# A change to a kernel

A Trainium2 kernel in raw Bass. Each change is traced through the code before it is run; then its result is given, and at the end why.

## The inputs

From the reference program:

~~~python
D_MODEL = 1024
BATCH = 1
SEQ = 256
DEPTH = 2
HEAD_DIM = 64
BLOCK = 128
A_HEADS = 8
A_KV_HEADS = 2
WINDOW = 128
B_HEADS = 8
FOX_BIAS_INIT = 3.0
C_HEADS = 8
IDX_HEADS = 4
IDX_DIM = 64
DSA_TOPK_MAX = 256
D_HEADS = 8
MLA_Q_RANK = 256
MLA_KV_RANK = 128
MLA_NOPE = 64
MLA_ROPE = 32
MLA_V = 64
ROPE_THETA = 10000.0
N_EXPERTS = 16
N_GROUPS = 4
EXPERTS_PER_GROUP = N_EXPERTS // N_GROUPS
TOPK_GROUPS = 1
TOPK_EXPERTS = 2
D_FF_EXPERT = 512
LN_EPS = 1e-5
RMS_EPS = 1e-6
ALPHA = (2 * DEPTH) ** 0.25
BETA = (8 * DEPTH) ** -0.25
N_EVEN = (DEPTH + 1) // 2
N_ODD = DEPTH // 2
MIX_WIDTH = A_HEADS * HEAD_DIM + B_HEADS * HEAD_DIM
EVEN_SIZES = (A_HEADS * HEAD_DIM, A_KV_HEADS * HEAD_DIM, A_KV_HEADS * HEAD_DIM,
              B_HEADS * HEAD_DIM, B_HEADS * HEAD_DIM, B_HEADS * HEAD_DIM, B_HEADS)
EVEN_VALUE_SLOTS = (2, 5)
ODD_VALUE_SLOTS = (2,)
N_SUB = 3
HALF_STEP = 0.5
D_FF = 2816
CONV_WIDTH = 4
EPS = 1e-6
LRU_WIDTH = D_MODEL
LRU_HEADS = 8
LRU_C = 8.0
def setup_inputs(seed=0):
    out = dict(first_inputs(seed))
    for name, value in second_inputs(seed + 1).items():
        if name != "x":
            out[name + "_2"] = value
    return out
def setup_inputs(seed=0):
    import zlib
    import numpy as np
    out = dict(_drawn_inputs(seed))
    spreads = {}
    factors = {'even_b_f': 40.008,
     'even_sinks': 2.713,
     'odd_q_norm': 8.0,
     'odd_kv_norm': 8.0,
     'lru_ba_2': 8.0,
     'lru_bx_2': 8.0,
     'ssd_conv_b_2': 3.327,
     'ssd_d_2': 3.231,
     'mlstm_conv_b_2': 2.97,
     'mlstm_norm_g_2': 2.886,
     'mlstm_skip_2': 4.309}
    for name, (base, spread) in spreads.items():
        noise = np.random.default_rng([zlib.crc32(name.encode()), seed]).standard_normal(out[name].shape)
        drawn = base * np.exp(spread * noise) if base else spread * noise
        out[name] = jnp.asarray(drawn.astype(out[name].dtype))
    for name, factor in factors.items():
        out[name] = (out[name] * factor).astype(out[name].dtype)
    return out
~~~

## The kernel

This version passes the check below. Parts that the changes do not touch are left out, as marked.

~~~python
from contextlib import ExitStack
import numpy as np
import concourse.bass as bass
from concourse import mybir
ALU = mybir.AluOpType
ACT = mybir.ActivationFunctionType
F32 = mybir.dt.float32
F32R = mybir.dt.float32r
AX = mybir.AxisListType
P = 128
T = 256
TT = T // P
D = 1024
KD = D // P
# ... lines 15 to 21 left out
NE, DFE = 16, 512
# ... lines 23 to 26 left out
AW = D
MOD_TURNS = {"moe0": 0, "moe1": 3, "ffn00": 6, "ffn01": 10, "ffn10": 14}
MOD_SUBS = {"moe1": (0,), "ffn00": (1, 2), "ffn01": (3,), "ffn10": (4,), "mlstm": (5,)}
LAST_TURN = {"moe0": 2, "moe1": 5, "ffn00": 9, "ffn01": 13, "ffn10": 17}
DENSE = 4
PACK = 8
# ... lines 33 to 38 stand in the diff
    return [m for m, x in enumerate(MOD_POINTS) if x == (i, at)]
N_UNIT = 2 * DENSE + NE - DENSE
def moe_pieces():
# ... lines 42 to 49 left out
PIECE_AT = {x: p for p, x in enumerate(MOE_PIECES)}
# ... lines 51 to 56 left out
PC = 256
# ... lines 58 to 65 left out
        self.name, self.kind, self.n, self.u, self.cb, self.ub, self.v2, self.me = name, kind, n, u, cb, ub, v2, me
# ... lines 67 to 69 left out
        self.pieces, self.used, self.n_proj, self.before = [], [], 0, None
# ... lines 71 to 137 left out
def make_plan(a):
    items, plan = [], []
    def project(r, w, spans=None, pc=PC):
        src = w.rearrange("(k p) n -> p k n", p=P)
        for lo, hi in spans or [(lo, min(lo + PW, w.shape[1])) for lo in range(0, w.shape[1], PW)]:
# ... lines 143 to 145 left out
        r.n_proj = len(r.pieces)
    def by_tile(r):
# ... lines 148 to 150 left out
        for p in range(4, r.n_proj):
            q = p + 1 if r.quarter[p] is None else p
            r.after_tile.setdefault(r.frees[q], []).append(p)
        r.frees += [whole[-3], whole[-1]]
    def output(r, w):
        src = w.rearrange("(k p) n -> p k n", p=P)
        for k in range(0, w.shape[0] // P, 4):
            r.pieces += [(len(items), D, k2, D, 2) for k2 in (0, 2)]
            items.append([(a0 * D, (a1 - a0, D), src[:, k + a0:k + a1, :]) for a0, a1 in ((0, 2), (2, 3), (3, 4))])
    u = chunks = units = v2 = moes = steps = splits = norms = used = pieces = 0
    for name in STAGES:
        r = Stage(name=name, kind=name.rstrip("01"), n=len(items), u=u, cb=chunks, ub=units, v2=v2, me=moes)
        r.wb, r.pb, r.sb = used, pieces, splits
# ... lines 164 to 197 stand in the diff
                used += 1
                r.forget_used = used
            used += -(-r.pieces[p][3] // P) if name in ("hyb", "mlstm") and p < r.n_proj else 1
            r.used.append(used)
# ... lines 202 to 207 left out
        plan.append(r)
    work = [r for r in plan if r.kind != "mod"]
    for r, after in zip(work, work[1:]):
        after.before = r
    for r, after in zip(plan, plan[1:]):
        r.scaled_by_pool = r.kind in ("even", "moe", "odd") and after.kind in ("even", "moe", "odd")
    return items, plan, v2
def program(nc, a, out):
    items, plan, v2_end = make_plan(a)
    with ExitStack() as ctx:
        sems = {}
        def S(name):
            if name not in sems:
                sems[name] = ctx.enter_context(nc.semaphore(name))
            return sems[name]
        def sb(name, shape, dt=F32):
# ... lines 224 to 227 left out
        XT = sb("XT", [P, KD, T])
# ... lines 229 to 246 left out
        WGH, WGL = (sb(n, [P, 2, 2 * KD * P], F32R) for n in ("WGH", "WGL"))
        WTH, WTL = (sb(n, [P, KD * 16], F32R) for n in ("WTH", "WTL"))
        XTB = sb("XTB", [P, 2, KD, T], F32R)
        XTH, XTL = XTB[:, 0, :, :], XTB[:, 1, :, :]
        with nc.sbuf_tensor("AR", [P, NAR], F32) as AR:
            pass
        WDH, WDL = (sb(n, [P, 2, D], F32R) for n in ("WDH", "WDL"))
        W3H, W3L = (sb(n, [P, PIECE], F32R) for n in ("W3H", "W3L"))
        HTH, HTL = (sb(n, [P, 2, 512], F32R) for n in ("HTH", "HTL"))
# ... lines 256 to 260 left out
        PS = ctx.enter_context(nc.psum_tensor("PS", [P, 8, 512], F32))
# ... lines 262 to 346 left out
        ZH = carve(4096, 8, T)
# ... lines 348 to 365 left out
        ZM = carve(4144, 16, T)
# ... lines 367 to 375 left out
        SPX = [XN[0:4, 1, i * T:(i + 1) * T] for i in range(4)] + [EM[0:4, 0:T], PM[0:4, 0:T]]
# ... lines 377 to 416 left out
        TILE_OF = {r.name: [(p, j) for p in range(r.n_proj) for j in range(-(-r.pieces[p][3] // P))]
# ... lines 418 to 435 left out
        def piece(r, p):
            n, width, c, w, k = r.pieces[p]
            b = (p + len(r.pieces)) % 2
            if k == KD:
                raw = ring[:, n % SLOTS, 0:KD * width].rearrange("p (k w) -> p k w", k=KD)[:, :, c:c + w]
            else:
                raw = ring[:, n % SLOTS, 0:4 * D].rearrange("p (k w) -> p k w", k=4)[:, c:c + k, :]
            if not r.quarter or p >= r.n_proj:
                flats = [W[:, b, :] for W in (WGH, WGL)]
            elif r.quarter[p] is None:
                flats = [WTH, WTL]
            else:
                half, at = r.quarter[p] // 2, r.quarter[p] % 2 * KD * P
                flats = [W[:, half, at:at + KD * P] for W in (WGH, WGL)]
            hi, lo = (W[:, 0:k * w].rearrange("p (k w) -> p k w", k=k) for W in flats)
            return raw, hi, lo
# ... lines 452 to 456 left out
        def expert_piece(r, p):
            s = p % 6
            raw = ring[:, (r.n + s // 3) % SLOTS, (s % 3) * PIECE:(s % 3 + 1) * PIECE]
            hi, lo = ((WGH[:, 0, :], WGL[:, 0, :]), (WGH[:, 1, :], WGL[:, 1, :]),
# ... lines 461 to 481 left out
        def packed_pair(i):
            x0 = ((i - PACK) // 2 % 2) * P
            src = PS[:, 6:8, :].rearrange("p b (k e s) -> p e (b k) s", k=4, e=2)
# ... lines 485 to 488 left out
        def _(sp):
# ... lines 490 to 505 left out
            def experts(r):
# ... lines 507 to 510 left out
                for p, (i, what, h) in enumerate(MOE_PIECES):
# ... lines 512 to 520 left out
                    if what == "down":
                        src = w_down[e].rearrange("a (c p) n -> p (a c) n", p=P)[:, 2 * h:2 * h + 2, :]
                    else:
                        src = (w_up if what == "up" else w_gate)[e].rearrange("a (k p) n -> p (a k) n", p=P)
                        src = src[:, 4 * h:4 * h + 4, :]
# ... lines 526 to 558 left out
        def _(pool):
            def ld(dst, src, name):
                pool.dma_start(dst, src, allow_slow_non_contiguous=True).then_inc(S(name), 16)
# ... lines 562 to 568 left out
            for name, (at, n) in ROWS.items():
                shape = a[name].shape
                names = "abcde"[:len(shape)]
                src = a[name].rearrange(f"{' '.join(names)} -> ({' '.join(names)})").rearrange("(r c) -> r c", c=P)
# ... lines 573 to 617 left out
            for n, r in enumerate(plan):
# ... lines 619 to 624 left out
                if r.name == "odd":
                    if r.n:
                        pool.wait_ge(S("w_used"), r.wb)
                    ld(WUQ, a["odd_w_uq"][0].rearrange("(k p) n -> p k n", p=P), "late_load")
                    ld(WUKV, a["odd_w_ukv"][0], "late_load")
                if r.name == "hyb":
                    if r.n:
                        pool.wait_ge(S("w_used"), r.wb)
# ... lines 633 to 644 left out
                if r.scaled_by_pool:
                    pool.wait_ge(S("ln_load"), 32 * (r.ln + 1))
                    pool.wait_ge(S("xt_ps"), 4 * (plan[n + 1].u + 1))
# ... lines 648 to 654 stand in the diff
                    pool.wait_ge(S("scaled"), TT * (r.ln + 1))
                    for t in range(TT):
# ... lines 657 to 668 left out
                if r.name == "mlstm":
                    pool.wait_ge(S("w_used"), r.wb)
                    pool.wait_ge(S("xt_ps"), 4 * (r.u + 1))
                    pool.wait_ge(S("later_load"), 16 * N_LATER)
                    for h in range(4):
                        if h == 2:
                            pool.wait_ge(S("row_ps"), r.v2 + 1)
# ... lines 676 to 684 left out
            if FINAL:
                if plan[-1].ln:
                    pool.wait_ge(S("x_ready"), plan[-1].ln)
# ... lines 688 to 691 left out
        def _(pe):
# ... lines 693 to 700 left out
            def trn(u, src):
                if u == 0:
                    pe.wait_ge(S("con_load"), 16)
                for t in range(TT):
                    pe.wait_ge(S(f"xn{t}"), u + 1)
                    for j in range(4):
                        for i in range(2):
                            ins = nc.tensor.transpose(PS[:, 4 + j, i * T + t * P:i * T + (t + 1) * P],
                                                      src[:, t, (2 * j + i) * P:(2 * j + i + 1) * P], ID)
                        if t == TT - 1:
                            ins.then_inc(S("xt_ps"), 1)
            def keep_warm(bank, n):
                for _ in range(n):
# ... lines 714 to 720 stand in the diff
                _, hi, lo = piece(r, p)
                last = p == len(r.pieces) - 1
                by_k = [(k, t) for k in range(2) for t in range(TT)]
                for k, t in sorted(by_k, key=lambda x: x[1]) if last else by_k:
                    if last and k == 0 and t == 1:
                        ins.then_inc(S("y0"), 1)
                    for q, (x_, w_) in enumerate(((XTH, hi), (XTH, lo), (XTL, hi))):
                        for h in range(2):
                            ins = mm(PSY[:, t, 512 * h:512 * h + 512], x_[:, k0 + k, t * P:(t + 1) * P],
                                     w_[:, k, 512 * h:512 * h + 512], start=p == r.n_proj and k == 0 and q == 0,
                                     stop=last and k == 1 and q == 2, skip_group_check=True)
                ins.then_inc(S("w_used"), 1)
            def project(r, evac):
                for p in range(r.n_proj):
                    w, i, c0 = r.pieces[p][3], p // 3, PC * (p % 3)
# ... lines 736 to 740 left out
                        pe.wait_ge(S("forget"), 1)
                    if c0 == 0 and i >= 2:
# ... lines 743 to 757 stand in the diff
                if j == 0:
                    pe.wait_ge(S("piece_lo"), r.pb + p + 1)
                if f >= banks:
# ... lines 761 to 768 stand in the diff
                ins.then_inc(S("w_used"), 1)
            def attention(r, units):
                groups = GROUPS[r.name]
                first = {i: g for g, (_, i) in enumerate(groups)}
# ... lines 773 to 835 left out
            def forget_gates(r):
# ... lines 837 to 840 left out
                ins.then_inc(S("w_used"), 1)
            def even(r):
                trn(r.u, X)
                pe.wait_ge(S("xt"), 8 * (r.u + 1))
# ... lines 845 to 849 left out
                pe.wait_ge(S("xt"), 8 * (r.u + 2))
                out_rows(r)
            def odd(r):
                trn(r.u, X)
                pe.wait_ge(S("xt"), 8 * (r.u + 1))
# ... lines 855 to 898 left out
                pe.wait_ge(S("xt"), 8 * (r.u + 2))
                out_rows(r)
            def hidden_layer(r, beside):
                turn = MOD_TURNS.get(r.name)
                def gate_up(j):
                    pe.wait_ge(S("lo_gu"), r.cb + j + 1)
# ... lines 905 to 918 stand in the diff
                    pe.wait_ge(S("hidden"), r.cb + j + 1)
                def rows(j, t, terms):
                    last = not exists(r, j, 1)
                    b = j % 2
                    for q in terms:
                        h_, w_ = ((HTH, WDH), (HTH, WDL), (HTL, WDH))[q]
                        for h in range(2):
                            ins = mm(PSY[:, t, 512 * h:512 * h + 512], h_[:, b, t * P:(t + 1) * P],
                                     w_[:, b, 512 * h:512 * h + 512], start=j == 0 and q == 0,
                                     stop=last and q == 2, skip_group_check=True)
                    return ins
                def down(j):
                    ready(j)
                    rows(j, 0, (0, 1, 2))
                    rows(j, 1, (0, 1, 2)).then_inc(S("w_used"), 1)
                def last_downs(j):
# ... lines 935 to 939 left out
                    rows(j, 1, (1, 2)).then_inc(S("w_used"), 1)
                    rows(j + 1, 1, (0, 1, 2)).then_inc(S("w_used"), 1)
                gate_up(0)
                beside()
                for j in range(CH * r.items):
                    if exists(r, j, 1):
                        gate_up(j + 1)
                    if turn is not None and j % 5 == 4 and j < 15:
                        if j == 4:
                            pe.wait_ge(S("row"), r.v2 + 1)
# ... lines 950 to 971 left out
            def gate_row(r):
                pe.wait_ge(S("diag"), r.v2 + 1)
                for j in range(2):
                    ins = mm(PS[:, 6 + j, :], ONES[:, 0:P],
                             DG[:, 4 * j:4 * j + 4, :].rearrange("p k d -> p (k d)"), start=True, stop=True)
                ins.then_inc(S("row_ps"), 1)
            def moe(r):
                base, units, picks = N_PIECE * r.me, N_UNIT * r.me, (NE - DENSE) * r.me
# ... lines 980 to 1013 left out
                def up_all(i, halves=(0, 1)):
                    for h in halves:
# ... lines 1016 to 1022 stand in the diff
                                pe.wait_ge(S("mod_out"), turn + 1)
                            ins = expand(6 + t if i else 2 + t, i, t, h, w)
# ... lines 1025 to 1027 left out
                def gate_all(i, h):
                    w = weights(i, "gate", h)
                    if h == 0:
                        if i:
                            pe.wait_ge(S("m_htl"), units + unit(i - 1, 1) + 1)
# ... lines 1033 to 1045 left out
                def gate_picked(i):
                    for h in range(2):
                        w = weights(i, "gate", h)
                        if h == 0 and i <= PACK:
                            pe.wait_ge(S("m_htl"), units + unit(i - 1, 1 if i == DENSE else 0) + 1)
                        if h == 0 and i > PACK:
                            pe.wait_ge(S("m_h"), units + unit(i - 1) + 1)
                        ins = expand(4, i, 0, h, w) if i < PACK else expand_packed(4, i, h, w)
                        ins.then_inc(S("m_used"), 1)
                def turned(i, t=0):
                    u = unit(i, t)
                    pe.wait_ge(S("m_h"), units + u + 1)
# ... lines 1058 to 1060 left out
                def down_all(i, halves=(0, 1)):
                    if i == 0:
                        pe.wait_ge(S("m_route"), 5 * r.me + 2)
                    for h in halves:
                        w = weights(i, "down", h)
                        for t in range(TT):
                            u = unit(i, t)
                            pe.wait_ge(S("m_htl"), units + u + 1)
                            for c in range(2):
                                lhs = slice((2 * h + c) * P, (2 * h + c + 1) * P)
                                for q, (h_, m) in enumerate(((HTH, 0), (HTH, 1), (HTL, 0))):
                                    for n in range(2):
                                        ins = mm(PSY[:, t, 512 * n:512 * n + 512], h_[:, u % 2, lhs],
                                                 w[m][:, c, 512 * n:512 * n + 512],
                                                 start=i == 0 and h == 0 and c == 0 and q == 0, stop=False,
                                                 skip_group_check=True)
                        ins.then_inc(S("m_used"), 1)
                def down_picked(i, h):
                    u = unit(i)
                    if h == 0:
                        pe.wait_ge(S("m_htl"), units + u + 1)
# ... lines 1082 to 1094 left out
                def down_last():
                    u = unit(NE - 1)
                    pe.wait_ge(S("m_htl"), units + u + 1)
# ... lines 1098 to 1107 left out
                def scattered_last():
# ... lines 1109 to 1118 left out
                    ins.then_inc(S("w_used"), 1)
                def gathered(i):
                    pe.wait_ge(S("m_pick"), picks + pair(i)[-1] - DENSE + 1)
                    if i == DENSE:
                        pe.wait_ge(S("x_ready"), r.ln)
                        pe.wait_ge(S("m_h"), units + unit(i - 1, 1) + 1)
# ... lines 1125 to 1132 left out
                def marks(i):
                    if i < DENSE:
                        pe.wait_ge(S("m_htl"), units + unit(i, 1) + 1)
                    elif i < PACK:
                        pe.wait_ge(S("m_h"), units + unit(i) + 1)
# ... lines 1138 to 1150 left out
                def scattered(i):
                    pe.wait_ge(S("m_s"), marked(r, i))
                    pe.wait_ge(S("m_yl"), sums + i - DENSE + 1)
                    for t in range(TT):
                        for y_ in (YH, YL):
                            for n in range(2):
                                ins = mm(PSY[:, t, 512 * n:512 * n + 512], SEL[:, i % 2, t * P:(t + 1) * P],
                                         y_[:, 512 * n:512 * n + 512], start=False, stop=False,
                                         skip_group_check=True)
                    ins.then_inc(S("m_sc"), 1)
                def slot(i):
                    if i == 2:
                        pe.wait_ge(S("m_htl"), units + unit(i - 1) + 1)
# ... lines 1164 to 1179 left out
                for k in range(KD):
                    pe.wait_ge(S("xt"), 8 * r.u + k + 1)
# ... lines 1182 to 1228 left out
            def ffn(r):
                trn(r.u, XN)
                hidden_layer(r, lambda: gate_row(r))
            def mod(r):
# ... lines 1233 to 1242 stand in the diff
                        pe.wait_ge(S("row"), r.v2 + 1)
                    if LRU_AT <= f < LRU_AT + 8:
# ... lines 1245 to 1254 left out
                for m, src in enumerate((AC, DTR)):
                    for t in range(TT):
                        ins = nc.tensor.transpose(PS[:, 1, 32 * m + 16 * t:32 * m + 16 * t + 16],
                                                  src[0:16, t * P:(t + 1) * P], ID[0:16, 0:16])
# ... lines 1259 to 1294 left out
                def squares(g):
                    pe.wait_ge(S("sq"), g + 1)
                    for j in range(4):
# ... lines 1298 to 1304 stand in the diff
                        squares(0)
                        lru_out(2)
# ... lines 1307 to 1316 left out
            def mlstm(r):
                trn(r.u, XN)
                def gates_add(k, src):
# ... lines 1320 to 1329 stand in the diff
                    if 4 <= f < 20:
                        pe.wait_ge(S("tile_out"), EV_BASE["mlstm"] + f - 3)
# ... lines 1332 to 1376 left out
                def values(h):
                    pe.wait_ge(S("pm"), h + 1)
                    pe.wait_ge(S("v2"), 2 * (h + 1))
                    for t in range(TT):
                        for s in range(t + 1):
                            c0 = s * T if t == s else P
                            ins = mm(PS[:, 4, MW + t:MW + t + 1], PM[:, c0:c0 + P], ONES[:, 0:1],
                                     start=s == 0, stop=s == t)
                    for t in range(TT):
                        for s in range(t + 1):
                            c0 = s * T if t == s else P
                            ins = mm(PS[:, 6 + t, :], PM[:, c0:c0 + P], VM[:, s, :], start=s == 0, stop=s == t)
                    ins.then_inc(S("num_ps"), 1)
                def normed(h):
                    pe.wait_ge(S("hn"), h + 1)
                    pe.wait_ge(S("v2"), 2 * min(h + 2, 4))
# ... lines 1393 to 1401 left out
                    scores(h + 1)
                    normed(h)
# ... lines 1404 to 1410 stand in the diff
                out_rows(r, 1)
            if plan[0].kind != "even":
                columns()
            for r in plan:
# ... lines 1415 to 1438 left out
        def _(act):
# ... lines 1440 to 1468 left out
            def trn_out(r, u, mod=False, norm=False):
                for k in range(KD):
                    act.wait_ge(S("xt_ps"), 4 * u + k // 2 + 1)
                    src = PS[:, 4 + k // 2, (k % 2) * T:(k % 2 + 1) * T]
                    if mod:
                        i = r.layer * 3 + r.sub
                        f(XT[:, k, :], src, ACT.Identity, scale=MODA[:, i, k:k + 1],
                          bias=MOD[:, r.layer, r.sub * 24 + k:r.sub * 24 + k + 1]).then_inc(S("xt"), 1)
                    elif norm and r is not plan[0]:
                        n = {"moe0": 0, "odd": 1, "moe1": 2}[r.name] * KD + k
                        f(XT[:, k, :], src, ACT.Identity, scale=col("ln_g", n), bias=col("ln_b", n))\
                            .then_inc(S("xt"), 1)
                    else:
                        f(XT[:, k, :], src, ACT.Copy).then_inc(S("xt"), 1)
            def squares(r):
                root_of_squares()
            def high(r, p):
# ... lines 1486 to 1489 left out
                if r.quarter and p < r.n_proj + 2:
                    if r.frees[p] is not None:
                        act.wait_ge(S("w_used"), r.used[r.frees[p]])
                    elif r.quarter[p] is not None:
                        act.wait_ge(S("gate_up"), r.cb - 1 + r.quarter[p] // 2)
                elif p >= 2:
                    act.wait_ge(S("w_used"), r.used[p - 2])
# ... lines 1497 to 1500 left out
                raw, hi, _ = piece(r, p)
                f(hi, raw, ACT.Copy).then_inc(S("piece_hi"), 1)
# ... lines 1503 to 1511 left out
            def gate_row_out(r):
                act.wait_ge(S("row_ps"), r.v2 + 1)
# ... lines 1514 to 1632 left out
            def mod_load(r, m):
# ... lines 1634 to 1639 left out
                src = a["ada_w_2"][turn // 9, k * P:(k + 1) * P, AW * (turn % 9):AW * (turn % 9 + 1)]
                act.dma_start(ADW[:, q % 2, :], src).then_inc(S(f"mod_land{q % 2}"), 16)
            def expert_high(r, p):
# ... lines 1643 to 1650 left out
                elif r.before:
                    act.wait_ge(S("w_used"), r.before.used[p - 2])
                raw, hi, _ = expert_piece(r, p)
                f(hi, raw, ACT.Copy).then_inc(S("m_hi"), 1)
            def split_high(r, j, gate_up):
                s, b = (r.n + j // CH) % SLOTS, j % 2
                gu, dn = raw_slot(r, j)
                if gate_up:
# ... lines 1659 to 1665 left out
                    elif r.before:
                        act.wait_ge(S("w_used"), r.before.used[j - 2])
                    f(WGH[:, b, :].rearrange("p (k f) -> p k f", f=P), gu, ACT.Copy).then_inc(S("hi_gu"), 1)
                else:
                    act.wait_ge(S(f"w_land{s}"), LANDS[r.n + j // CH])
                    if j >= 2:
                        act.wait_ge(S("w_used"), r.wb + j - 1)
                    f(WDH[:, b, :], dn, ACT.Copy).then_inc(S("hi_dn"), 1)
            def hidden_start(r):
                split_high(r, 1, True)
                if r.wb:
                    act.wait_ge(S("w_used"), r.wb)
# ... lines 1678 to 1703 left out
            def moe(r):
                base, units, picks = N_PIECE * r.me, N_UNIT * r.me, (NE - DENSE) * r.me
# ... lines 1706 to 1712 left out
                def silu(i, t=0):
                    u = unit(i, t)
                    act.wait_ge(S("m_used"), base + PIECE_AT[i, "gate", 1] + 1)
                    if u >= 2:
                        act.wait_ge(S("m_h"), units + u - 1)
                    f(SGM[:, u % 2, :], PS[:, 4 + t, :], ACT.Silu).then_inc(S("m_unit"), 1)
                def hidden_high(i, t=0):
                    u = unit(i, t)
                    act.wait_ge(S("m_tr"), units + u + 1)
                    f(HTH[:, u % 2, :], PS[:, 4 + t, :], ACT.Copy).then_inc(S("m_unit"), 1)
                def picked_high(i):
                    x0 = (i % 2) * P
                    act.wait_ge(S("m_xg"), picks + pair(i)[-1] - DENSE + 1)
                    if i >= PACK:
                        src, hi, _ = packed_pair(i)
                        f(hi, src, ACT.Copy).then_inc(S("m_xgh"), 2)
# ... lines 1729 to 1751 left out
                def packed_silu(i):
                    act.wait_ge(S("m_tr"), units + unit(i) + 1)
                    f(SGT, PS[:, 4, T:2 * T], ACT.Silu).then_inc(S("m_unit"), 1)
                def packed_high(i):
                    act.wait_ge(S("m_h"), units + unit(i) + 1)
# ... lines 1757 to 1763 left out
                act.wait_ge(S("w_used"), r.wb)
# ... lines 1765 to 1767 left out
                mod_load(r, 1)
                expert_high(r, 2)
# ... lines 1770 to 1776 stand in the diff
                    f(CACT, col("c_2", 0, KD), ACT.Silu).then_inc(S("c_act"), 1)
                after(0, "up", 0)
# ... lines 1779 to 1846 left out
            def tap(r, f_, raw, banks, dst, w, b, n, i):
                act.wait_ge(S("w_used"), r.wb + f_ + 1)
# ... lines 1849 to 1851 left out
            def tile_out(r, f_, dst, banks):
                act.wait_ge(S("w_used"), r.wb + f_ + 1)
                f(dst, PS[:, f_ % banks, 0:T], ACT.Copy).then_inc(S("tile_out"), 1)
            def hyb(r):
# ... lines 1856 to 1860 left out
                for f_, k in enumerate(HYB_TILES):
# ... lines 1862 to 1878 left out
                    elif k == 36:
                        act.wait_ge(S("w_used"), r.wb + f_ + 1)
# ... lines 1881 to 1942 left out
            def mlstm(r):
# ... lines 1944 to 1964 left out
                for h in range(4):
# ... lines 1966 to 1974 left out
                    for t in range(TT):
                        act.wait_ge(S("v2_ps"), 2 * h + t + 1)
                        f(VM[:, t, :], PS[:, 2 + t, :], ACT.Copy).then_inc(S("v2"), 1)
# ... lines 1978 to 1981 left out
                    for t, (c0, c1) in enumerate(((0, T), (T, MW))):
                        f(EM[:, c0:c1], PS[:, 4, c0:c1], ACT.Exp, bias=GTOK[:, 0, t, h:h + 1]).then_inc(S("em_exp"), 1)
                    if h == 0:
                        f(ZM, ZM, ACT.Silu).then_inc(S("zm"), 1)
# ... lines 1986 to 1997 left out
        def _(dve):
# ... lines 1999 to 2008 left out
            def tt(out_, x_, y_, op=ALU.mult):
                return V.tensor_tensor(out_, x_, y_, op)
# ... lines 2011 to 2015 left out
            def softplus(out_, x_, a_, e, d, w, beside=None):
# ... lines 2017 to 2033 left out
                c(ts(w, x_, 0.0, None, ALU.max))
                c(stt(out_, d, 2.0, w, ALU.mult, ALU.add))
            def low(r, p):
                if p >= len(r.pieces):
                    return
                dve.wait_ge(S("piece_hi"), r.pb + p + 1)
                raw, hi, lo = piece(r, p)
                tt(lo, raw, hi.bitcast(F32), ALU.subtract).then_inc(S("piece_lo"), 1)
# ... lines 2042 to 2048 left out
            def expert_low(r, p):
                if p >= N_PIECE:
                    return
# ... lines 2052 to 2061 stand in the diff
                def finish(t):
                    inverse(RSTD[:, t:t + 1], SD[:, t:t + 1], r.name, f"ln{t}")
                    if not r.scaled_by_pool:
# ... lines 2065 to 2068 left out
                    else:
                        ts(X[:, t, :], X[:, t, :], MV[:, t, 0:1], RSTD[:, t:t + 1], ALU.subtract, ALU.mult)\
                            .then_inc(S("xn1"), 1)
                for t in range(TT):
                    if t == 0:
                        dve.wait_ge(S("y0"), work.index(r) + 1)
                    else:
                        dve.wait_ge(S("w_used"), r.we)
# ... lines 2077 to 2107 left out
            def residual_gate(r):
                dve.wait_ge(S("row"), r.v2 + 1)
                for t in range(TT):
                    if t == 0:
                        dve.wait_ge(S("y0"), work.index(r) + 1)
                    else:
                        dve.wait_ge(S("w_used"), r.we)
# ... lines 2115 to 2118 left out
                dve.wait_ge(S("xres"), TT * (r.v2 + 2))
# ... lines 2120 to 2321 left out
            def split_low(r, j, gate_up):
                b = j % 2
                gu, dn = raw_slot(r, j)
                if gate_up:
                    dve.wait_ge(S("hi_gu"), r.cb + j + 1)
                    high = WGH[:, b, :].bitcast(F32).rearrange("p (k f) -> p k f", f=P)
                    tt(WGL[:, b, :].rearrange("p (k f) -> p k f", f=P), gu, high, ALU.subtract).then_inc(S("lo_gu"), 1)
                else:
                    dve.wait_ge(S("hi_dn"), r.cb + j + 1)
                    tt(WDL[:, b, :], dn, WDH[:, b, :].bitcast(F32), ALU.subtract).then_inc(S("lo_dn"), 1)
# ... lines 2332 to 2346 left out
            def hidden_layer(r):
                turn = MOD_TURNS.get(r.name)
                def hidden(j):
# ... lines 2350 to 2356 left out
                    if j >= 2:
                        dve.wait_ge(S("w_used"), r.wb + j - 1)
                    then(tt(HR[:, b, :], SG[:, b, :], PS[:, 4 + b, T:2 * T]))
                    then(V.tensor_copy(HTH[:, b, 0:T], HR[:, b, :]))
                    tt(HTL[:, b, 0:T], HR[:, b, :], HTH[:, b, 0:T].bitcast(F32), ALU.subtract).then_inc(S("hidden"), 1)
# ... lines 2362 to 2381 left out
                    if q is not None:
                        mod_product(q + 1)
# ... lines 2384 to 2392 stand in the diff
                turn = MOD_TURNS[r.name]
                def after(i, what, h):
                    expert_low(r, PIECE_AT[i, what, h] + 4)
                def hidden(i, t=0):
# ... lines 2397 to 2406 left out
                    if u >= 2:
                        dve.wait_ge(S("m_tr"), units + u - 1)
# ... lines 2409 to 2415 left out
                def picked_low(i):
                    x0 = (i % 2) * P
                    dve.wait_ge(S("m_xgh"), picks + pair(i)[-1] - DENSE + 1)
                    if i >= PACK:
                        src, hi, lo = packed_pair(i)
                        tt(lo, src, hi.bitcast(F32), ALU.subtract).then_inc(S("m_xgl"), 2)
                        return
                    tt(XTL[:, :, x0:x0 + P], PS[:, 6:8, :].rearrange("p b (k s) -> p (b k) s", s=P),
                       XTH[:, :, x0:x0 + P].bitcast(F32), ALU.subtract).then_inc(S("m_xgl"), 1)
# ... lines 2425 to 2558 left out
            def conv4(dst, x_, w, b, n, i, sem):
                for k in (2, 1):
                    c(stt(dst, x_[:, k:k + T], col(w, k * n + i), dst, ALU.mult, ALU.add))
                stt(dst, x_[:, 0:T], col(w, i), dst, ALU.mult, ALU.add).then_inc(S(sem), 1)
            def hyb(r):
# ... lines 2564 to 2570 left out
                for f_, k in enumerate(HYB_TILES):
# ... lines 2572 to 2589 left out
                    if f_ == DT_AT:
# ... lines 2591 to 2594 left out
                        dve.wait_ge(S("row_ps"), r.v2 + 1)
# ... lines 2596 to 2614 left out
                def gelu(q):
                    k = 2 * q
                    dve.wait_ge(S("gelu_tanh"), q + 1)
# ... lines 2618 to 2624 stand in the diff
                dve.wait_ge(S("acd"), 1)
                for t in range(TT):
                    for j in range(2):
# ... lines 2628 to 2669 left out
                def normed(g):
                    inverse(H2_RS[:, g, :], H2_RS[:, g, :], "hyb", g)
                    for k in range(4 * g, 4 * g + 4):
# ... lines 2673 to 2679 stand in the diff
                normed(1)
                low(r, r.n_proj + 6)
                low(r, r.n_proj + 7)
                residual_gate(r)
            def mlstm(r):
# ... lines 2685 to 2705 left out
                x_ = SPX[4]
# ... lines 2707 to 2712 left out
                c(stt(G_, PS[0:4, 6, 0:T], BF[0:4, 3:4], F_, ALU.add, ALU.subtract))
                c(V.tensor_tensor_scan(x_, ONES[0:4, :], G_, 0.0, ALU.mult, ALU.max))
                c(tt(MR_, F_, x_, ALU.add))
                c(ts(NMR, x_, -1.0))
# ... lines 2717 to 2724 left out
                    dve.wait_ge(S("kq_ps"), h + 1)
                    stt(PM, PS[:, 5, 0:MW], 512 ** -0.5, EM, ALU.mult, ALU.mult).then_inc(S("pm"), 1)
# ... lines 2727 to 2733 stand in the diff
                    dve.wait_ge(S("enm"), 1)
                    den = PS[:, 4, MW:MW + 2]
# ... lines 2736 to 2748 left out
                    for t in range(TT):
                        c(ts(HN[:, t, :], HN[:, t, :], MV[:, t, 0:1], RSTD[:, t:t + 1], ALU.subtract, ALU.mult))
# ... lines 2751 to 2757 left out
                    for j in range(4):
# ... lines 2759 to 2761 left out
                              col("mlstm_norm_g_2", k),
                              XC[:, k, :], ALU.mult, ALU.add))
                        c(tt(ZM[:, k, :], ZM[:, k, :], XC[:, k, :]))
# ... lines 2765 to 2771 stand in the diff
                low(r, r.n_proj + 7)
                modulation(r)
# ... lines 2774 to 2784 left out
            if plan[0].kind != "even":
                columns()
            for r in plan:
# ... lines 2788 to 2806 left out
~~~

## The check

Each version is built for the chip and then run in the instruction-level simulator with its race detector on. The run must end, and the outputs must be finite and agree with the reference within bounds. A version can fail by a data race, a semaphore race, a deadlock, NaN or inf, wrong values, a read of memory that it has not written, or a refusal by the build. The simulator fills memory that was never written with NaN and refuses most reads of bytes that still belong to an earlier tile. The race detector takes semaphore waits and drains, with what follows from them, as order. Queue order serves between TensorE's matmuls and transposes, except in the row-tile case below; on another engine it does not order a compute instruction's write after an earlier compute instruction's read, whatever the distance. It also counts as data races, when nothing orders them, two engines on one PSUM bank and 32-partition quadrant, reads included; two matmuls from different row tiles of one tiling mode into one bank and quadrant; and two Pool instructions in which different Q7 cores both read or both write the same 16 partitions, the cores being counted from each operand's start partition. A wait on an engine's compute instruction covers its earlier compute instructions. Most reads of SBUF or PSUM bytes last written under another tensor's name are refused, padding included.

## Change 1, to the kernel above

~~~diff
--- before.py
+++ after.py
@@ -33,6 +33,9 @@
 PIECE = 2048
 N_PIECE = 6 * NE
 MOD_SLOTS = (2, 5)
+X_PARTS = [(0, 1), (1, 1), (2, 2), (4, 2), (6, 2)]
+X_OF = [0, 1, 2, 2, 3, 3, 4, 4]
+XS = len(X_PARTS)
 MOD_POINTS = [(1, at) for at in range(6)] + [(2, 2), (2, 3)] + [(3, at) for at in range(6)] + [(4, 4)] * 2 + \
     [(5, 4)] * 2 + [(i, at) for i in (6, 7) for at in (1, 4, 4)]
 def mod_at(i, at):
@@ -164,34 +167,34 @@
         if name == "even":
             project(r, a["even_w_in"][0], EVEN_SPANS)
             output(r, a["w_o"][0])
-            u, units, splits = u + 2, units + 16, splits + KD
+            u, units, splits = u + 2, units + 16, splits + XS + KD // 2
         elif name == "odd":
             project(r, a["odd_w_in"][0])
             output(r, a["w_o"][1])
-            u, units, splits = u + 2, units + 16, splits + KD
+            u, units, splits = u + 2, units + 16, splits + XS + KD // 2
         elif r.kind == "moe":
             r.layer = int(name[-1])
             items.extend([None] * MOE_G)
-            splits += KD // 2
+            splits += XS
             u, moes = u + 1, moes + 1
         elif r.kind == "ffn":
             r.layer, r.i, r.sub = int(name[3]), int(name[4]), 2 * int(name[4])
             r.items, r.hs = FFN_G, steps
             items.extend([None] * FFN_G)
-            splits += KD // 2
+            splits += XS
             u, chunks, v2, steps = u + 1, chunks + CH * FFN_G, v2 + 1, steps + 2 * CH * FFN_G
         elif name == "hyb":
             r.layer, r.sub = 0, 1
             project(r, a["hyb_w_in_2"][0], HYB_SPANS, P)
             by_tile(r)
             output(r, a["hyb_w_out_2"][0])
-            u, v2, splits = u + 1, v2 + 1, splits + 3 * KD // 2
+            u, v2, splits = u + 1, v2 + 1, splits + XS + KD
         elif name == "mlstm":
             r.layer, r.sub = 1, 1
             project(r, a["mlstm_w_up_2"][0], None, P)
             by_tile(r)
             output(r, a["mlstm_w_down_2"][0])
-            u, v2, splits = u + 1, v2 + 1, splits + 3 * KD // 2
+            u, v2, splits = u + 1, v2 + 1, splits + XS + KD
         r.end = len(items)
         for p in range(len(r.pieces)):
             if name == "even" and p == 6:
@@ -648,7 +651,7 @@
                     if plan[n + 1].kind == "moe":
                         pool.wait_ge(S("m_route"), 5 * plan[n + 1].me + 5)
                     else:
-                        pool.wait_ge(S("x_low"), plan[n + 1].sb + KD // 2)
+                        pool.wait_ge(S("x_low"), plan[n + 1].sb + XS)
                     for t in range(TT):
                         nc.gpsimd.tensor_tensor(X[:, t, :], X[:, t, :], ROWB[:, 0, :], ALU.mult)\
                             .then_inc(S("scaled"), 1)
@@ -714,7 +717,7 @@
                     nc.tensor.transpose(PS[:, bank, 0:P], ID, ID)
             def out_rows(r, half=0):
                 for q in range(4):
-                    out_piece(r, r.n_proj + 4 * half + q, 2 * q, r.sb + KD // 2 * (1 + half))
+                    out_piece(r, r.n_proj + 4 * half + q, 2 * q, r.sb + XS + KD // 2 * half)
             def out_piece(r, p, k0, split):
                 pe.wait_ge(S("piece_lo"), r.pb + p + 1)
                 pe.wait_ge(S("x_low"), split + k0 // 2 + 1)
@@ -743,15 +746,29 @@
                         pe.wait_ge(S(evac), i - 1)
                     pe.wait_ge(S("piece_lo"), r.pb + p + 1)
                     _, hi, lo = piece(r, p)
-                    for t in range(TT):
-                        for k in range(KD):
-                            if p == 0 and t == 0 and k % 2 == 0:
-                                pe.wait_ge(S("x_low"), r.sb + k // 2 + 1)
-                            for q, (x_, w_) in enumerate(((XTH, hi), (XTH, lo), (XTL, hi))):
-                                ins = mm(PS[:, 4 * (i % 2) + 2 * t + c0 // 512, c0 % 512:c0 % 512 + w],
-                                         x_[:, k, t * P:(t + 1) * P], w_[:, k, :],
-                                         start=k == 0 and q == 0, stop=k == KD - 1 and q == 2)
+                    by_tile = [(k, t) for t in range(TT) for k in range(KD)]
+                    for k, t in sorted(by_tile) if p == 0 else by_tile:
+                        if p == 0 and t == 0:
+                            pe.wait_ge(S("x_low"), r.sb + X_OF[k] + 1)
+                        for q, (x_, w_) in enumerate(((XTH, hi), (XTH, lo), (XTL, hi))):
+                            ins = mm(PS[:, 4 * (i % 2) + 2 * t + c0 // 512, c0 % 512:c0 % 512 + w],
+                                     x_[:, k, t * P:(t + 1) * P], w_[:, k, :],
+                                     start=k == 0 and q == 0, stop=k == KD - 1 and q == 2)
                     ins.then_inc(S("w_used"), 1)
+            def first_tiles(r):
+                tiles = []
+                for f in range(2):
+                    p, j = TILE_OF[r.name][f]
+                    pe.wait_ge(S("piece_lo"), r.pb + p + 1)
+                    tiles.append(tuple(w[:, :, j * P:j * P + P] for w in piece(r, p)[1:]))
+                for k in range(KD):
+                    pe.wait_ge(S("x_low"), r.sb + X_OF[k] + 1)
+                    for f, (hi, lo) in enumerate(tiles):
+                        for q, (w_, x_) in enumerate(((hi, XTH), (hi, XTL), (lo, XTH))):
+                            ins = mm(PS[:, f, 0:T], w_[:, k, :], x_[:, k, :],
+                                     start=k == 0 and q == 0, stop=k == KD - 1 and q == 2)
+                        if k == KD - 1:
+                            ins.then_inc(S("w_used"), 1)
             def project_tile(r, f, banks):
                 p, j = TILE_OF[r.name][f]
                 w = min(P, r.pieces[p][3] - j * P)
@@ -761,8 +778,6 @@
                     pe.wait_ge(S("tile_out"), EV_BASE[r.name] + f - banks + 1)
                 _, hi, lo = piece(r, p)
                 for k in range(KD):
-                    if f == 0 and k % 2 == 0:
-                        pe.wait_ge(S("x_low"), r.sb + k // 2 + 1)
                     for q, (w_, x_) in enumerate(((hi, XTH), (hi, XTL), (lo, XTH))):
                         ins = mm(PS[0:w, f % banks, 0:T], w_[:, k, j * P:j * P + w], x_[:, k, :],
                                  start=k == 0 and q == 0, stop=k == KD - 1 and q == 2)
@@ -905,14 +920,15 @@
                     if j >= 2:
                         pe.wait_ge(S("hidden"), r.cb + j - 1)
                     b = j % 2
-                    for m in range(2):
-                        for k in range(KD):
-                            if j == 0 and m == 0 and k % 2 == 0:
-                                pe.wait_ge(S("x_low"), r.sb + k // 2 + 1)
-                            w = slice((m * KD + k) * P, (m * KD + k + 1) * P)
-                            for q, (w_, x_) in enumerate(((WGH, XTH), (WGH, XTL), (WGL, XTH))):
-                                ins = mm(PS[:, 4 + b, m * T:(m + 1) * T], w_[:, b, w], x_[:, k, :],
-                                         start=k == 0 and q == 0, stop=k == KD - 1 and q == 2)
+                    by_half = [(k, m) for m in range(2) for k in range(KD)]
+                    for k, m in sorted(by_half) if j == 0 else by_half:
+                        if j == 0 and m == 0:
+                            pe.wait_ge(S("x_low"), r.sb + X_OF[k] + 1)
+                        w = slice((m * KD + k) * P, (m * KD + k + 1) * P)
+                        for q, (w_, x_) in enumerate(((WGH, XTH), (WGH, XTL), (WGL, XTH))):
+                            ins = mm(PS[:, 4 + b, m * T:(m + 1) * T], w_[:, b, w], x_[:, k, :],
+                                     start=k == 0 and q == 0 and (m == 0 or j > 0), stop=k == KD - 1 and q == 2,
+                                     skip_group_check=j == 0)
                     ins.then_inc(S("gate_up"), 1)
                 def ready(j):
                     pe.wait_ge(S("lo_dn"), r.cb + j + 1)
@@ -1016,7 +1032,7 @@
                         w = weights(i, "up", h)
                         for t in range(TT):
                             if i == 0 and t == 0:
-                                pe.wait_ge(S("x_low"), r.sb + 2 * h + 2)
+                                pe.wait_ge(S("x_low"), r.sb + X_OF[4 * h + 3] + 1)
                             if i > 1 and h == 0:
                                 pe.wait_ge(S("m_h"), units + unit(i - 1, t) + 1)
                             if i == 3 and h == 0 and t == 1:
@@ -1233,10 +1249,10 @@
                 pass
             def hyb(r):
                 trn(r.u, XN)
-                for f in range(37):
+                first_tiles(r)
+                gate_row(r)
+                for f in range(2, 37):
                     project_tile(r, f, 6)
-                    if f == 1:
-                        gate_row(r)
                     if f == LRU_AT:
                         pe.wait_ge(S("late_load"), 64)
                         pe.wait_ge(S("conv"), 8)
@@ -1298,7 +1314,7 @@
                         ins = mm(PS[:, 4, 0:T], ONES[:, 0:P], XBC[:, 4 * g + j, :], start=j == 0, stop=j == 3)
                     ins.then_inc(S("sq_ps"), 1)
                 def lru_out(q):
-                    out_piece(r, r.n_proj + q, 2 * q, r.sb + KD // 2)
+                    out_piece(r, r.n_proj + q, 2 * q, r.sb + XS)
                 for h in range(18):
                     if h == 12:
                         pe.wait_ge(S("eh"), 2 * 11)
@@ -1320,10 +1336,10 @@
                     at = 64 * (k // 8) + 4 * (k % 8)
                     mm(PS[0:36, 6, 0:T], WGT[:, :, :, :, :].rearrange("p g m k e -> p (g m k e)")[:, at:at + 36], src,
                        start=k == 16, stop=k == 15).then_inc(S("gadd"), 1)
-                for f in range(32):
+                first_tiles(r)
+                gate_row(r)
+                for f in range(2, 32):
                     project_tile(r, f, 6)
-                    if f == 1:
-                        gate_row(r)
                     if f == 4:
                         pe.wait_ge(S("row"), r.v2 + 1)
                         pe.wait_ge(S("fold"), N_FOLD)
@@ -1404,7 +1420,7 @@
                 values(3)
                 pe.wait_ge(S("ym_read"), 3)
                 for q in range(4):
-                    out_piece(r, r.n_proj + q, 2 * q, r.sb + KD // 2)
+                    out_piece(r, r.n_proj + q, 2 * q, r.sb + XS)
                     if q == 1:
                         pe.wait_ge(S("den_read"), 4)
                         normed(3)
@@ -1770,7 +1786,7 @@
                 expert_high(r, 3)
                 act.wait_ge(S("con_load"), 32 + 32 * (r.me + 1))
                 f(TRI[:, :], TRI_IN, ACT.Copy).then_inc(S("m_prep"), 1)
-                act.wait_ge(S("x_low"), r.sb + KD // 2)
+                act.wait_ge(S("x_low"), r.sb + XS)
                 f(ST[0:1, 93:94], EPSC[0:1, 1:2], ACT.Silu)
                 if r.me == 0:
                     act.wait_ge(S("cols"), ROW_TILES)
@@ -2052,10 +2068,10 @@
                 dve.wait_ge(S("m_hi"), N_PIECE * r.me + p + 1)
                 raw, hi, lo = expert_piece(r, p)
                 tt(lo, raw, hi.bitcast(F32), ALU.subtract).then_inc(S("m_lo"), 1)
-            def split_tiles(n, k0, src):
-                V.tensor_copy(XTH[:, k0:k0 + 2, :], src).then_inc(S("x_high"), 1)
+            def split_tiles(n, k0, src, m=2):
+                V.tensor_copy(XTH[:, k0:k0 + m, :], src).then_inc(S("x_high"), 1)
                 dve.wait_ge(S("x_high"), n + 1)
-                tt(XTL[:, k0:k0 + 2, :], src, XTH[:, k0:k0 + 2, :].bitcast(F32), ALU.subtract).then_inc(S("x_low"), 1)
+                tt(XTL[:, k0:k0 + m, :], src, XTH[:, k0:k0 + m, :].bitcast(F32), ALU.subtract).then_inc(S("x_low"), 1)
             def residual_norm(r):
                 if r.ln:
                     dve.wait_ge(S("x_ready"), r.ln)
@@ -2384,9 +2400,10 @@
             def hidden_start(r):
                 split_low(r, 0, False)
             def split_x(r, again=False):
-                for k in range(0, KD, 2):
-                    dve.wait_ge(S("xt"), 8 * (r.u + again) + k + 2)
-                    split_tiles(r.sb + KD // 2 * again + k // 2, k, XT[:, k:k + 2, :])
+                parts = [(k, 2) for k in range(0, KD, 2)] if again else X_PARTS
+                for n, (k, m) in enumerate(parts):
+                    dve.wait_ge(S("xt"), 8 * (r.u + again) + k + m)
+                    split_tiles(r.sb + XS * again + n, k, XT[:, k:k + m, :], m)
             def moe(r):
                 base, units, picks = N_PIECE * r.me, N_UNIT * r.me, (NE - DENSE) * r.me
                 sums = (NE - DENSE + 1) * r.me
@@ -2618,7 +2635,7 @@
                     g, h_ = GA[:, k:k + 2, :], H2[:, k:k + 2, :]
                     c(stt(h_, h_, 1.0, g, ALU.add, ALU.mult))
                     c(stt(g, h_, 0.5, XL[:, k:k + 2, :], ALU.mult, ALU.mult))
-                    split_tiles(r.sb + KD // 2 + q, k, g)
+                    split_tiles(r.sb + XS + q, k, g)
                 dve.wait_ge(S("acd_ps"), 1)
                 c(ts(ACD[:, 0:32], PS[:, 1, 0:32], -1.0))
                 V.tensor_copy(ACD[:, 32:64], PS[:, 1, 32:64]).then_inc(S("acd"), 1)
@@ -2673,7 +2690,7 @@
                         c(stt(ZH[:, k, :], ZH[:, k, :], col("ssd_norm_g_2", k), H2_RS[:, g, :], ALU.mult, ALU.mult))
                         if k % 2 == 1:
                             dve.wait_ge(S("w_used"), r.used[r.n_proj + k // 2])
-                            split_tiles(r.sb + KD + k // 2, k - 1, ZH[:, k - 1:k + 1, :])
+                            split_tiles(r.sb + XS + KD // 2 + k // 2, k - 1, ZH[:, k - 1:k + 1, :])
                 normed(0)
                 mean_square(1)
                 low(r, r.n_proj + 5)
@@ -2727,7 +2744,7 @@
                 def out_split(q):
                     low(r, r.n_proj + q + 2)
                     dve.wait_ge(S("w_used"), r.used[r.n_proj + q])
-                    split_tiles(r.sb + KD + q, 2 * q, ZM[:, KD + 2 * q:KD + 2 * q + 2, :])
+                    split_tiles(r.sb + XS + KD // 2 + q, 2 * q, ZM[:, KD + 2 * q:KD + 2 * q + 2, :])
                 probs(0)
                 for h in range(4):
                     dve.wait_ge(S("num_ps"), h + 1)
@@ -2765,7 +2782,7 @@
                     mark().then_inc(S("ym_read"), 1)
                     if h == 2:
                         for k in range(0, KD, 2):
-                            split_tiles(r.sb + KD // 2 + k // 2, k, ZM[:, k:k + 2, :])
+                            split_tiles(r.sb + XS + k // 2, k, ZM[:, k:k + 2, :])
                 for q in range(1, 4):
                     out_split(q)
                 low(r, r.n_proj + 6)
~~~

### Trace

1. Hunks in order.
- Constants: `X_PARTS`, `X_OF`, `XS` = 5. The first x split goes from 4 parts to 5: tiles 0, 1, 2-3, 4-5, 6-7.
- Plan: `splits` per stage becomes 9 (even, odd), 5 (moe, ffn), 13 (hyb, mlstm).
- Pool: the `x_low` wait target becomes `sb + XS`.
- `out_rows`: base is `sb + XS + 4*half`.
- `project`: piece 0 runs k-major over t, with new `x_low` targets. PSUM banks 0 and 2.
- `first_tiles`: new; tiles 0 and 1 interleaved by k in banks 0 and 1.
- `project_tile`: loses its `x_low` wait.
- `gate_up`: chunk 0 runs k-major over both halves of bank 4; `start` altered.
- moe `up_all`, hyb, `lru_out`, mlstm, the ACT wait: targets and call sites.
- DVE: `split_tiles` gains `m`; `split_x` walks `X_PARTS`; four later split bases move.

2. Do the split counts agree? For a ffn, n runs 0..4, so `x_high` and `x_low` go from sb+1 to sb+5, and `splits` grows by 5. For even, the second pass has base sb+5 and four parts, ending at sb+9. For hyb, lru parts use `r.sb + XS + q`, q=0..3, to sb+9; normed parts use `r.sb + XS + KD // 2 + k // 2`, k=1,3,5,7, to sb+13. For mlstm, the h=2 loop gives sb+6..sb+9 and `out_split` gives sb+10..sb+13. All agree with the plan.

3. Do consumers name the right part? `X_OF` = 0,1,2,2,3,3,4,4, so k=0 waits sb+1, k=1 sb+2, k=3 sb+3, k=7 sb+5. `up_all` waits `X_OF[3]+1` = 3 (tiles 0-3), then `X_OF[7]+1` = 5. `out_piece` at k0=6 in half 0 waits sb+5+3+1 = sb+9, the last part of that group; the mlstm second half adds 4. The ACT and Pool waits at sb+5 mean the whole first split. These close.

4. Does `split_x` read XT before it is written? The wait is `8 * (r.u + again) + k + m`: part 0 waits 8u+1, part 1 8u+2, part 2 8u+4, part 4 8u+8. ACT increments `xt` once per tile in k order, so the XT reads are covered. A new fact follows: part 0 now becomes ready after ACT's k=0 copy alone. Before, it needed 8u+2, hence both k=0 and k=1.

5. What did the old two-tile part also protect? `trn` puts tiles 2j and 2j+1 in bank 4+j, and ACT reads them back with `src = PS[:, 4 + k // 2, (k % 2) * T:(k % 2 + 1) * T]`. Tile 0 is bank 4 columns 0:256; tile 1 is bank 4 columns 256:512. Any PE write to bank 4 must therefore wait for two ACT reads.

6. `project` piece 0: i=0, c0=0, so banks are 2t, that is 0 and 2. Each t has its own bank, so each k=0 `start` clears only its own group's bits. The transposed tiles in banks 4-7 are not touched. PSY from the stage before is read by DVE before `xn1`, and `trn` waits `xn1`. By k=7 the `x_low` wait is sb+5, so all eight ACT copies are done before i=1 can use banks 4-7. This closes.

7. `first_tiles`: banks 0 and 1, one group each, so neither `start` touches the other. The increments come at k=7, tile 0 first, matching `tile_out`'s `r.wb + f_ + 1`. Could waiting for piece 1 before tile 0 deadlock? `after_tile` starts at p=4, so pieces 0 to 3 are not queued behind tiles; the list that fills `frees` is left out, but nothing printed makes piece 1 wait for tile 0. `gate_row` still follows tile 1, when every ACT copy is covered by sb+5, so banks 6 and 7 are free. No fault printed.

8. `gate_up(0)` accumulation: the order is (0,0),(0,1),(1,0),... in bank 4. The `start` is only on k=0, m=0, q=0. The Trainium skill's PSUM page says that a first matmul clears the written bits of the whole bank in the quadrants it writes, and that a later matmul without the flag overwrites where the bit is clear. So m=1 at k=0 overwrites columns 256:512, then accumulates, and neither group loses its sum. For j>0 the halves run one after the other with both starts. The flags are right.

9. `gate_up(0)` against ACT: when may the first write to bank 4 issue? PE waits `lo_gu` at r.cb+1, then at k=0 `pe.wait_ge(S("x_low"), r.sb + X_OF[k] + 1)`, that is sb+1. With b=0, j=0 it then writes `PS[:, 4 + b, m * T:(m + 1) * T]`: bank 4 columns 0:256 for m=0, and straight after, columns 256:512 for m=1, with no further wait until k=1. DVE posts sb+1 after `xt` ≥ 8u+1, which covers only ACT's k=0 copy. ACT's k=1 copy reads bank 4 columns 256:512 and is ordered before only `xt` = 8u+2, which part 1 (sb+2) waits for.

10. Does another printed wait cover it? `ffn` is `trn(r.u, XN)` then `hidden_layer`, whose first act is `gate_up(0)`; no `xt` wait stands between. The only other wait is `lo_gu`, whose chain goes through `hi_gu` on ACT. It would order the read if the chunk 0 weight split were issued on ACT after the k=1 copy. ACT's ffn order is left out. `split_high` for early chunks waits on `r.before.used[j - 2]`, the previous stage's releases, and `hidden_start` already does chunk 1, which points to weight splits issued ahead of the transposes. Nothing printed gives the missing edge.

11. In the old code the same write waited sb+1 with part 0 needing 8u+2, so both ACT reads of bank 4 were covered. From k=1 on, the new code waits sb+2, but six matmuls on bank 4 have been released by then. The m=0 ones share bank and quadrants with ACT's read; the m=1 ones overwrite the very columns being read. The PSUM page counts a TensorE write and a ScalarE read in one bank and quadrant as a collision even at disjoint columns.

12. The moe stage is safe from this: PE waits `xt` per k in its router loop, and the first up outputs go to banks 2 and 3.

13. Weighing: counts, flags, `project` and `first_tiles` hold. The fault is the first chunk of every ffn stage, where tile 0's single part releases a write to a bank still holding tile 1 unread. DVE's copy and subtract may give ACT time in practice, so values may come out right, but between two engines the detector takes only waits and drains, with what follows from them, as order. The forecast is a data race on PSUM bank 4 between PE and ACT; the reserve is ACT's unprinted order.

Verdict before the run: it fails with a data race (chance of passing: 14 in 100).

### Result

The version failed with a data race.

~~~text
PsumBankConflict: PSUM bank conflict (core 0): PE WRITE(PS) and the earlier Activation READ(PS) both use PSUM bank 4, partitions 0-31, and nothing orders them: the earlier instruction is Activation instruction #672 and engine PE is only synchronized with Activation instructions through #671.
Prior Instruction I-17497 : ACT Activation wait:S[xt_ps]>=25 out=[dt.float32@XT_set+256:[[2048, 128], [1, 256]]] in=[dt.float32@PS_set+2304:[[4096, 128], [1, 256]], dt.float32@MOD_set+1:[[144, 128], [1, 1]], dt.float32@MODA_set+1:[[48, 128], [1, 1]], 0] func=ActivationFunctionType.Identity  update:S[xt]++1
Current Instruction I-7261 :  PE Matmult wait:S[x_low]>=29 out=[dt.float32@PS_set+2048:[[4096, 128], [1, 256]]] in=[dt.float32r@XTB_set:[[4096, 128], [1, 256]], dt.float32r@WGH_set:[[4096, 128], [1, 128]]] start_tensor_calc=True stop_tensor_calc=False tile_size=(128, 128) tile_position=(0, 0) 
~~~

## Trying a fix

Step 9 found it: `xt_ps`>=25 and PS offset 2304 identify ACT's k=1 copy at u=6; `x_low`>=29 is sb+1 with sb=28, releasing PE at offset 2048, bank 4. `gate_up(0)` needs both ACT reads first; the other `X_OF` consumers use other banks initially.

~~~diff
--- before.py
+++ after.py
@@ -921,4 +921,6 @@
                         pe.wait_ge(S("hidden"), r.cb + j - 1)
                     b = j % 2
+                    if j == 0:
+                        pe.wait_ge(S("xt"), 8 * r.u + 2)
                     by_half = [(k, m) for m in range(2) for k in range(KD)]
                     for k, m in sorted(by_half) if j == 0 else by_half:
~~~

`xt` at 8u+2 means that ACT has completed both copies out of bank 4, so PE's first write is ordered after them. Bank 5 follows only after k=7 waits sb+5. ACT's copies need no result of `gate_up(0)`, and part 1 already required the same count, so no deadlock arises. Later `xt` increments follow the counted ones. The remaining risk is a hidden fault in `first_tiles` or the interleaved accumulation. Chance of passing: 88 in 100.

The patched version passed the check.

The run confirms that ordering ACT's k = 1 copy before `gate_up(0)` removes the race; the patched version was not run on a chip. The patch cures the fault and keeps the five parts and both k-major orders. It gives up only the start of the k = 0 matmuls before that copy ends. The new `project` order and `first_tiles` passed along with it, but no run tested them alone.

## Why change 1 failed

The deciding rule is in the message and in the Trainium skill's PSUM page: two engines on one bank and quadrant collide, even at disjoint columns. Before the change part 0 held two tiles and waited for `xt` at 8u + 2, so `x_low` at sb + 1 covered both reads. A chip could raise `PSUM_COLLISION` when the two overlap, and the m = 1 matmuls could overwrite unread columns. How often they overlap is not run.

The trace in hindsight. Step 9 decided it, and steps 5 and 11, which give the shared bank and the old protection, hold with it.

Step 10 rested on ACT's left-out order for the ffn weight splits, and the result settles it: PE was synchronized only through #671. Step 6's remark on PSY and step 7's on the `frees` list also leaned on left-out lines. The patched version passed, so the check found no fault in them. That the timing may spare the values (step 13) is not run.

To carry over. When a first part of a split is made smaller so that a consumer starts sooner, check which other reads its old wait covered, above all a neighbouring tile in the same PSUM bank that the consumer then writes.
